# A change to a kernel

A Trainium2 kernel in Tile for eight cores. Each change is traced through the code before it is run; then its result is given, and at the end why.

## The inputs

From the reference program:

~~~python
D_MODEL = 1024
BATCH = 1
SEQ = 2048
DEPTH = 1
N_META = 16
HEAD_DIM = 64
N_HEADS = D_MODEL // HEAD_DIM
N_KV_HEADS = N_HEADS // 4
GQA_GROUP = N_HEADS // N_KV_HEADS
WINDOW = 128
ATTN_BLOCK = 128
ROPE_THETA = 500000.0
ROPE_DIM = HEAD_DIM // 4
ML_HEADS = 4
ML_V_DIM = D_MODEL // ML_HEADS
ML_QK_DIM = ML_V_DIM // 2
ML_CHUNK = 64
CONV_WIDTH = 4
RMS_EPS = 1e-6
LN_EPS = 1e-6
NEG_BIG = -1e30
ATTN_WIDTH = N_HEADS * HEAD_DIM
KV_WIDTH = N_KV_HEADS * HEAD_DIM
ML_QK_WIDTH = ML_HEADS * ML_QK_DIM
ML_WIDTH = ML_HEADS * ML_V_DIM
SPLIT_SIZES = (ATTN_WIDTH, KV_WIDTH, KV_WIDTH, ATTN_WIDTH,
               2 * ML_QK_WIDTH, ML_WIDTH, ML_HEADS, ML_HEADS, ML_WIDTH, ML_WIDTH,
               D_MODEL, D_MODEL)
IN_WIDTH = sum(SPLIT_SIZES)
SPLIT_POINTS = tuple(int(c) for c in np.cumsum(SPLIT_SIZES)[:-1])
kernel_name = "hybrid_swa_sink_mlstm_gated_merge"
_drawn_inputs = setup_float32
def setup_float32(seed: int = 0) -> dict:
    key = jax.random.key(0)
    ks = jax.random.split(key, 16)
    nrm = jax.random.normal
    x = nrm(ks[0], (BATCH, SEQ, D_MODEL), jnp.float32)
    meta_tokens = nrm(ks[1], (N_META, D_MODEL), jnp.float32)
    norm_pre = 1.0 + 0.01 * nrm(ks[2], (DEPTH, D_MODEL), jnp.float32)
    w_in = nrm(ks[3], (DEPTH, D_MODEL, IN_WIDTH), jnp.float32) * D_MODEL ** -0.5
    attn_sinks = 0.5 * nrm(ks[4], (DEPTH, N_HEADS), jnp.float32)
    conv_w = nrm(ks[5], (DEPTH, CONV_WIDTH, 2 * ML_QK_WIDTH), jnp.float32) * CONV_WIDTH ** -0.5
    conv_b = 0.01 * nrm(ks[6], (DEPTH, 2 * ML_QK_WIDTH), jnp.float32)
    i_bias = 0.1 * nrm(ks[7], (DEPTH, ML_HEADS), jnp.float32)
    f_bias = 3.0 + 3.0 * jax.random.uniform(ks[8], (DEPTH, ML_HEADS), jnp.float32)
    mlstm_gate_bias = jnp.concatenate([i_bias, f_bias], axis=-1)
    mlstm_head_norm = 1.0 + 0.01 * nrm(ks[9], (DEPTH, ML_WIDTH), jnp.float32)
    w_attn_out = nrm(ks[10], (DEPTH, ATTN_WIDTH, D_MODEL), jnp.float32) * ATTN_WIDTH ** -0.5
    w_mlstm_out = nrm(ks[11], (DEPTH, ML_WIDTH, D_MODEL), jnp.float32) * ML_WIDTH ** -0.5
    w_out = nrm(ks[12], (DEPTH, D_MODEL, D_MODEL), jnp.float32) * D_MODEL ** -0.5
    norm_post = 1.0 + 0.01 * nrm(ks[13], (DEPTH, D_MODEL), jnp.float32)
    return {"x": x, "meta_tokens": meta_tokens, "norm_pre": norm_pre, "w_in": w_in,
            "attn_sinks": attn_sinks, "conv_w": conv_w, "conv_b": conv_b,
            "mlstm_gate_bias": mlstm_gate_bias, "mlstm_head_norm": mlstm_head_norm,
            "w_attn_out": w_attn_out, "w_mlstm_out": w_mlstm_out, "w_out": w_out,
            "norm_post": norm_post}
def setup_float32(seed=0):
    import zlib
    import numpy as np
    out = dict(_drawn_inputs(seed))
    spreads = {}
    factors = {'norm_pre': 3.849,
     'attn_sinks': 64.0,
     'conv_b': 64.0,
     'mlstm_head_norm': 51.111,
     'norm_post': 43.069}
    for name, (base, spread) in spreads.items():
        noise = np.random.default_rng([zlib.crc32(name.encode()), seed]).standard_normal(out[name].shape)
        drawn = base * np.exp(spread * noise) if base else spread * noise
        out[name] = __import__('jax').numpy.asarray(drawn.astype(out[name].dtype))
    for name, factor in factors.items():
        out[name] = (out[name] * factor).astype(out[name].dtype)
    return out
def setup_inputs():
    return {k: jnp.asarray(v).astype(jnp.bfloat16) for k, v in setup_float32(0).items()}
~~~

## The kernel

This version passes the check below. Parts that the changes do not touch are left out, as marked.

~~~python
import contextlib
import numpy as np
import ml_dtypes
from concourse import bass, mybir
from concourse.libnrt import PhysicalAddress, get_dma_mask_from_physical, logical_to_physical_core_id
BF = mybir.dt.bfloat16
F32 = mybir.dt.float32
AF = mybir.ActivationFunctionType
ALU = mybir.AluOpType
AX = mybir.AxisListType
NPBF = ml_dtypes.bfloat16
D = 1024
NT = 400
M0, H0, O0 = 125, 141, 144
NK = NT - M0
C_AQ, C_AK, C_AV, C_AZ = 0, 1024, 1280, 1536
C_MQ, C_MK, C_MV, C_MI = 2560, 3072, 3584, 4608
C_MO, C_MZ, C_GA, C_GM = 4616, 5640, 6664, 7688
GROUPS = [list(range(8))]
HV = 129
P1 = 134
P2 = 132
NEG = -1e30
WB = (272, 275)
def input_shard_spec():
    return {}
def _tables():
    inv = (500000.0 ** (-np.arange(0, 16, 2, dtype=np.float32) / np.float32(16))).astype(np.float32)
    pc = np.zeros((8, 128, 2 * NT + WB[0] + WB[1]), np.float32)
    pc[:, :, 0:NT] = 1.0
    qi = np.arange(128)[:, None]
    kj = np.arange(256)[None, :]
    rel = qi + 128 - kj
    loc = (rel >= 0) & (rel < 128)
    for c in range(8):
        prev = 16 + 256 * c - 128 + np.arange(128)
        pos = np.concatenate([prev[:125], np.arange(16), prev[125:], 16 + 256 * c + np.arange(256)])
        pos = np.maximum(pos, 0).astype(np.float32)
        ang = (pos[None, :] * inv[:, None]).astype(np.float32)
        for h in range(2):
            for half in range(2):
# ... lines 42 to 57 left out
    cb = np.concatenate([np.eye(128, dtype=np.float32), rot], axis=1)
    trin = np.where(np.arange(128)[:, None] <= np.arange(128)[None, :], 0.0, 1e30)
    cf = np.concatenate([np.eye(128), trin], axis=1).astype(np.float32)
    sc = np.zeros((8, 128, 8), np.float32)
    for c in range(8):
        sc[c, :, 0] = 1.0 if c == 0 else 0.0
        sc[c, :, 1] = 0.0 if c == 0 else 1.0
        sc[c, :, 2 + c // 2] = 1.0
    sel4 = np.zeros((4, 4 * 128), np.float32)
    for h in range(4):
        sel4[h, h * 128 : (h + 1) * 128] = 1.0
    return pc, cb, cf, sc, sel4
def _route(arm, rank):
    phys = logical_to_physical_core_id(arm.logical - arm.logical % 8 + rank, arm.node_id_4)
    pa = PhysicalAddress.from_phys(phys, node_id=arm.node_id_4)
    return pa, get_dma_mask_from_physical(arm.pa.phys, phys)
def kernel(tc, ins, outs):
    nc = tc.nc
    V, S, G, T = nc.vector, nc.scalar, nc.gpsimd, nc.tensor
    out = outs[0]
    x = ins["x"]
    w_in = ins["w_in"]
    meta = ins["meta_tokens"]
    pc_np, cb_np, cf_np, sc_np, sel4_np = _tables()
    t_pc = nc.inline_tensor(pc_np.astype(NPBF), name="t_pc")
# ... lines 83 to 87 left out
    with contextlib.ExitStack() as st:
        cst = st.enter_context(tc.tile_pool(name="cst", bufs=1))
        act = st.enter_context(tc.tile_pool(name="act", bufs=1))
        big = st.enter_context(tc.tile_pool(name="big", bufs=1))
        wp = st.enter_context(tc.tile_pool(name="wp", bufs=5))
        wk = st.enter_context(tc.tile_pool(name="wk", bufs=2))
        pmm = st.enter_context(tc.tile_pool(name="pmm", bufs=3, space=bass.MemoryType.PSUM))
        pS = st.enter_context(tc.tile_pool(name="pS", bufs=2, space=bass.MemoryType.PSUM))
        pO = st.enter_context(tc.tile_pool(name="pO", bufs=1, space=bass.MemoryType.PSUM))
        ptp = st.enter_context(tc.tile_pool(name="ptp", bufs=2, space=bass.MemoryType.PSUM))
        xo = [act.tile([128, D], BF, name=f"xo{t}") for t in range(2)]
        xh = act.tile([128, D], BF, name="xh", tag="xh")
        xm = act.tile([16, D], BF, name="xm", tag="xm")
        pb = ((pid * 2 + 15) % 16) * 128
        cb = cst.tile([128, 256], BF, name="cb")
        idb, rot = cb[:, 0:128], cb[:, 128:256]
        cf = cst.tile([128, 256], F32, name="cf")
        idf, trin = cf[:, 0:128], cf[:, 128:256]
        sc = cst.tile([128, 8], F32, name="sc")
        par = cst.tile([56, 128], BF, name="par")
        gb = cst.tile([36, 1], BF, name="gb")
        V.memset(gb[:], 0.0)
        sink = cst.tile([128, 16], BF, name="sink")
        nc.sync.dma_start(out=xo[0][:], in_=x[0, bass.ds(pid * 256, 128), :])
        nc.sync.dma_start(out=xo[1][:], in_=x[0, bass.ds(pid * 256 + 128, 128), :])
        nc.scalar.dma_start(out=cb[:], in_=t_cb[:, :])
        nc.sync.dma_start(out=xh[0:125, :], in_=x[0, bass.ds(pb, 125), :])
        nc.scalar.dma_start(out=xh[125:128, :], in_=meta[0:3, :])
        nc.sync.dma_start(out=xm[13:16, :], in_=x[0, bass.ds(pb + 125, 3), :])
        nc.scalar.dma_start(out=xm[0:13, :], in_=meta[3:16, :])
        G.dma_start(out=par[0:8, :], in_=ins["norm_pre"][0, :].rearrange("(a b) -> a b", b=128))
        G.dma_start(out=par[8:40, :], in_=ins["conv_w"][0, :, :].rearrange("i (a b) -> (i a) b", b=128))
        G.dma_start(out=par[40:48, :], in_=ins["conv_b"][0, :].rearrange("(a b) -> a b", b=128))
        G.dma_start(out=par[48:56, :], in_=ins["mlstm_head_norm"][0, :].rearrange("(a b) -> a b", b=128))
        G.dma_start(out=gb[0:4, :], in_=ins["mlstm_gate_bias"][0, 0:4].unsqueeze(1))
        G.dma_start(out=gb[32:36, :], in_=ins["mlstm_gate_bias"][0, 4:8].unsqueeze(1))
        G.dma_start(out=sink[:], in_=ins["attn_sinks"][0, :].partition_broadcast(128))
        def load_w(src, c0, n, name):
            w = wp.tile([128, 8, n], BF, name=name, tag="w")
            nc.sync.dma_start(out=w[:], in_=src[0, :, c0 : c0 + n].rearrange("(k p) c -> p k c", p=128))
            return w
        wmv1 = load_w(w_in, C_MV + 512, 520, "wmv1")
        nc.sync.dma_start(out=sc[:], in_=t_sc[bass.ds(pid, 1), :, :].rearrange("a p f -> (a p) f"))
        nc.sync.dma_start(out=cf[:], in_=t_cf[:, :])
        wmk = load_w(w_in, C_MK, 512, "wmk")
        wmv0 = load_w(w_in, C_MV, 512, "wmv0")
        wmvs = act.tile([128, 8, 128], BF, name="wmvs", tag="gA")
# ... lines 135 to 137 left out
        sel4 = cst.tile([4, 512], F32, name="sel4")
        nc.sync.dma_start(out=sel4[:], in_=t_sel4[:, :])
        pcb = cst.tile([128, 2 * NT + WB[0] + WB[1]], BF, name="pcb")
        cosb, sinb = pcb[:, 0:NT], pcb[:, NT : 2 * NT]
        masks = (pcb[:, 2 * NT : 2 * NT + WB[0]], pcb[:, 2 * NT + WB[0] :])
        gpost = cst.tile([128, D], BF, name="gpost")
        wz = wk.tile([128, 512], BF, name="wz", tag="junk")
        V.memset(wz[:], 0.0)
        onec = cst.tile([128, 1], F32, name="onec")
        V.memset(onec[:], 1.0)
        lnw = wk.tile([128, 1], F32, name="lnw", tag="rs")
        S.activation(lnw[:], onec[:], AF.Exp)
        pw = pmm.tile([128, 512], F32, name="pw", tag="mm")
        for _ in range(14):
            T.matmul(pw[:], wz[:, 0:128], wz[:], start=True, stop=True)
        mhalf = cst.tile([128, 4], F32, name="mhalf")
        V.memset(mhalf[:], -0.5)
        ones_c = cst.tile([4, 128], F32, name="ones_c")
        V.memset(ones_c[:], 1.0)
        prm = cst.tile([128, 56], F32, name="prm")
        gpre, cvw, cvb, ghead = prm[:, 0:8], prm[:, 8:40], prm[:, 40:48], prm[:, 48:56]
        uT = act.tile([128, 8, NT], BF, name="uT")
        def norm_tile(xt, n):
            ss = wk.tile([128, 2], F32, name="ss")
            junk = wk.tile([128, D], BF, name="junk", tag="junk")
            S.activation(junk[:n, 0:512], xt[:n, 0:512], AF.Square, accum_out=ss[:n, 0:1])
            V.scalar_tensor_tensor(
                junk[:n, 512:], xt[:n, 512:], 1.0, xt[:n, 512:], ALU.mult, ALU.mult, accum_out=ss[:n, 1:2]
            )
            rs = wk.tile([128, 1], F32, name="rs")
            V.tensor_scalar(ss[:n, 0:1], ss[:n, 0:1], ss[:n, 1:2], D * 1e-6, ALU.add, ALU.add)
            G.tensor_tensor(rs[:n], ss[:n, 0:1], mhalf[:n, 0:1], ALU.pow)
            xs = wk.tile([128, D], BF, name="xs", tag="xs")
            V.tensor_scalar(xs[:n], xt[:n], rs[:n], D**0.5, ALU.mult, ALU.mult)
            pt = ptp.tile([128, 8, 128], BF, name="pt", tag="tp")
            for k in range(8):
                T.transpose(pt[:, k, 0:n], xs[:n, k * 128 : (k + 1) * 128], idb[0:n, 0:n])
            return pt
        def put_uT(pt, n, col):
            V.tensor_tensor(
                uT[:, :, col : col + n], pt[:, :, 0:n], gpre.unsqueeze(2).to_broadcast([128, 8, n]), ALU.mult
            )
        pt0 = norm_tile(xo[0], 128)
        pp = pO.tile([128, 56], BF, name="pp", tag="o")
        T.transpose(pp[:], par[:], idb[0:56, 0:56])
        V.tensor_copy(prm[:], pp[:])
        put_uT(pt0, 128, O0)
        put_uT(norm_tile(xo[1], 128), 128, O0 + 128)
        put_uT(norm_tile(xh, 128), 128, 0)
        put_uT(norm_tile(xm, 16), 16, 128)
        SQ = 0.25 * 128.0**-0.5
        cvqb = cst.tile([128, 4], F32, name="cvqb")
        V.tensor_scalar(cvqb[:], cvb[:, 0:4], SQ, None, ALU.mult)
        cvqw = cst.tile([128, 4, 4], F32, name="cvqw")
        V.tensor_scalar(cvqw[:], cvw.rearrange("p (i a) -> p i a", a=8)[:, :, 0:4], SQ, None, ALU.mult)
        gbf = cst.tile([36, 1], F32, name="gbf")
        V.tensor_copy(gbf[:], gb[:])
        hb = wk.tile([128, 8, 3], F32, name="hb")
        V.tensor_scalar(hb[:], uT[:, :, H0:O0], sc[:, 1:2], None, ALU.mult)
        V.scalar_tensor_tensor(uT[:, :, H0:O0], uT[:, :, H0 - 3 : H0], sc[:, 0:1], hb[:], ALU.mult, ALU.add)
        def projT(ps, w, lsl, c0, n):
            for k in range(8):
                T.matmul(ps, w[:, k, lsl], uT[:, k, c0 : c0 + n], start=(k == 0), stop=(k == 7))
        def projN(ps, t0, tn, w, csl):
            for k in range(8):
                T.matmul(ps, uT[:, k, t0 : t0 + tn], w[:, k, csl], start=(k == 0), stop=(k == 7))
        vx = act.tile([128, 2, 4, 2, 130], BF, name="vx")
        V.memset(vx[:, :, :, :, 128:130], 1.0)
        wg = cst.tile([128, 8, 36], BF, name="wg36")
        V.memset(wg[:], 0.0)
        V.tensor_copy(wg[:, :, 0:4], wmv1[:, :, 512:516])
        V.tensor_copy(wg[:, :, 32:36], wmv1[:, :, 516:520])
        def put_v(ci, w):
            for ti in range(2):
                ps = pmm.tile([128, 512], F32, name="ps", tag="mm")
                projN(ps[:], O0 + 128 * ti, 128, w, slice(0, 512))
                S.copy(
                    vx[:, ti, 2 * ci : 2 * ci + 2, :, 0:128], ps[:].rearrange("p (h u v) -> p h u v", h=2, u=2)
                )
        psg = pmm.tile([36, NK], F32, name="psg", tag="mm")
        projT(psg[:], wg, slice(0, 36), M0, NK)
        put_v(1, wmv1)
        rawk = act.tile([128, 4, 278], BF, name="rawk", tag="raw")
        V.memset(rawk[:, :, 0:3], 0.0)
        for h in range(4):
            ps = pmm.tile([128, 512], F32, name="ps", tag="mm")
            projT(ps[:, 0:NK], wmk, slice(h * 128, (h + 1) * 128), M0, NK)
            S.copy(rawk[:, h, 3:278], ps[:, 0:NK])
        put_v(0, wmv0)
        vms = act.tile([16, 130], BF, name="vms")
        V.memset(vms[:, 128:130], 1.0)
        psm = pmm.tile([128, 512], F32, name="ps", tag="mm")
        projN(psm[0:16, 0:128], M0, 16, wmvs, slice(0, 128))
        S.copy(vms[:, 0:128], psm[0:16, 0:128])
        rows = act.tile([4, 5, NK], F32, name="rows", tag="gB")
        li, fr, fa, lf, arow = (rows[:, i, :] for i in range(5))
        V.tensor_scalar(li, psg[0:4], gbf[0:4], None, ALU.add)
        V.tensor_scalar(fr, psg[32:36], gbf[32:36], None, ALU.add)
        V.scalar_tensor_tensor(fa, fr, -1.0, fr, ALU.mult, ALU.max)
        S.activation(fa, fa, AF.Exp, scale=-1.0)
        S.activation(fa, fa, AF.Ln, bias=1.0)
        V.scalar_tensor_tensor(lf, fr, 0.0, fa, ALU.min, ALU.subtract)
        R3 = act.tile([68, NK], F32, name="R3", tag="gC")
        V.memset(R3[:], 0.0)
        onesr = cst.tile([4, 256], F32, name="onesr")
        V.memset(onesr[:], 1.0)
        brow = act.tile([4, NK], F32, name="brow")
        crow = act.tile([4, NK], F32, name="crow")
        for c0, n in ((0, 16), (19, 256)):
            sl = slice(c0, c0 + n)
            V.tensor_tensor_scan(brow[:, sl], onesr[:, 0:n], lf[:, sl], 0.0, ALU.mult, ALU.add)
            V.tensor_tensor(arow[:, sl], li[:, sl], brow[:, sl], ALU.subtract)
            V.tensor_tensor_scan(crow[:, sl], arow[:, sl], arow[:, sl], -3.0e38, ALU.max, ALU.max)
            V.tensor_copy(R3[0:4, sl], arow[:, sl])
            V.tensor_copy(R3[32:36, sl], brow[:, sl])
            V.tensor_copy(R3[64:68, sl], crow[:, sl])
        pcol = pO.tile([128, 3, 68], F32, name="pcol", tag="o")
        for ti, (t0, tn) in enumerate(((19, 128), (147, 128), (0, 16))):
            T.transpose(pcol[:tn, ti, :], R3[:, t0 : t0 + tn], idf[0:68, 0:68])
        cols = act.tile([128, 3, 68], F32, name="cols")
        V.tensor_copy(cols[:, 0:2, :], pcol[:, 0:2, :])
        V.tensor_copy(cols[0:16, 2, :], pcol[0:16, 2, :])
        dg = act.tile([4, 16], F32, name="dg")
        V.tensor_scalar(dg[:, 0:4], idf[0:4, 0:4], crow[:, 274:275], None, ALU.mult)
        V.tensor_scalar(dg[:, 4:8], idf[0:4, 0:4], brow[:, 274:275], None, ALU.mult)
        V.tensor_scalar(dg[:, 8:12], idf[0:4, 0:4], crow[:, 15:16], 0.0, ALU.mult, ALU.max)
        V.tensor_scalar(dg[:, 12:16], idf[0:4, 0:4], brow[:, 15:16], None, ALU.mult)
        pab = pO.tile([128, 16], F32, name="pab", tag="o")
        T.matmul(pab[:], ones_c[:], dg[:], start=True, stop=True)
        AB = act.tile([128, 16], F32, name="AB")
        V.tensor_copy(AB[:], pab[:])
        wst = act.tile([128, 3, 4], F32, name="wst")
# ... lines 270 to 275 left out
        m0a = act.tile([128, 4], F32, name="m0a")
        V.tensor_tensor(m0a[:], AB[:, 8:12], AB[:, 12:16], ALU.add)
        V.tensor_tensor(m0a[:], m0a[:], sc[:, 2:6], ALU.mult)
        Mc = act.tile([128, 9], F32, name="Mc")
        V.tensor_reduce(Mc[:, 0:1], m0a[:], AX.X, ALU.add)
        kT = act.tile([128, 4, NK], BF, name="kT")
        cw = cvw.rearrange("p (i a) -> p i a", a=8)
        for h in range(4):
            acc = wk.tile([128, NK], F32, name="acc", tag="acc")
            acc2 = wk.tile([128, NK], F32, name="acc2", tag="acc2")
            G.tensor_scalar(
                acc[:], rawk[:, h, 0:275], cw[:, 0, 4 + h : 5 + h], cvb[:, 4 + h : 5 + h], ALU.mult, ALU.add
            )
            V.scalar_tensor_tensor(acc2[:], rawk[:, h, 1:276], cw[:, 1, 4 + h : 5 + h], acc[:], ALU.mult, ALU.add)
            V.scalar_tensor_tensor(acc[:], rawk[:, h, 2:277], cw[:, 2, 4 + h : 5 + h], acc2[:], ALU.mult, ALU.add)
            V.scalar_tensor_tensor(acc2[:], rawk[:, h, 3:278], cw[:, 3, 4 + h : 5 + h], acc[:], ALU.mult, ALU.add)
            th = wk.tile([128, NK], F32, name="th", tag="th")
            S.activation(th[:], acc2[:], AF.Tanh, scale=0.5)
            V.scalar_tensor_tensor(kT[:, h, :], th[:], 1.0, acc2[:], ALU.add, ALU.mult)
        kw = act.tile([128, 3, 4, 128], BF, name="kw", tag="kw")
        for ti, (c0, n) in enumerate(((19, 128), (147, 128), (0, 16))):
            pk = ptp.tile([128, 4, 128], BF, name="pk", tag="tp")
            for h in range(4):
                T.transpose(pk[:n, h, :], kT[:, h, c0 : c0 + n], idb)
            V.tensor_tensor(
                kw[:n, ti], pk[:n], wst[:n, ti, :].unsqueeze(2).to_broadcast([n, 4, 128]), ALU.mult
            )
        pay = act.tile([128, 8, P1], BF, name="pay", tag="pay")
        payf = pay[:].rearrange("p r f -> p (r f)").bitcast(F32).rearrange("p (h u f) -> p h u f", h=4, u=2)
        V.memset(payf[:, :, :, 64:65], 0.0)
        for h in range(4):
            pc = pO.tile([128, 2 * HV], F32, name="pc", tag="o")
# ... lines 308 to 312 left out
        pmt = pO.tile([128, HV], F32, name="pmt", tag="o")
        for h in range(4):
            T.matmul(pmt[:], kw[0:16, 2, h, :], vms[:, 0:HV], start=(h == 0), stop=(h == 3))
        Cs = act.tile([128, 8, HV], F32, name="Cs", tag="Cs")
        S.copy(Cs[:, 0, :], pmt[:])
        got = act.tile([128, 8, P1], BF, name="got", tag="got")
        with tc.collective(replica_groups=GROUPS, shared_outs=[got[:]], sems=1) as cc:
            (recv,) = cc.sems
            inc = cc.remote_dma_broadcast_einops(got[:], pay[:], remote_sem=recv, rearrange="R P S F -> S P R F")
# ... lines 322 to 324 left out
        kr = act.tile([128, 4, NT], BF, name="kr")
        def rope(dsts, src, cs, ncol):
            pr = pmm.tile([128, 512], F32, name="pr", tag="mm")
            T.matmul(pr[:, 0:ncol], rot, src, start=True, stop=True)
            tmp = wk.tile([128, NT], BF, name="rtmp", tag="rtmp")
            V.tensor_tensor(tmp[:, 0:ncol], pr[:, 0:ncol], sinb[:, cs : cs + ncol], ALU.mult)
            tmc = wk.tile([128, NT], BF, name="rtmc", tag="rtmc")
            G.tensor_tensor(tmc[:, 0:ncol], src, cosb[:, cs : cs + ncol], ALU.mult)
            for dst, rs_ in dsts:
                V.tensor_tensor(dst, tmc[rs_, 0:ncol], tmp[rs_, 0:ncol], ALU.add)
        lo, hi = slice(0, 64), slice(64, 128)
        for g2 in range(2):
            ps = pmm.tile([128, 512], F32, name="ps", tag="mm")
            projT(ps[:, 0:NT], wkv, slice(g2 * 128, (g2 + 1) * 128), 0, NT)
            ks = wk.tile([128, NT], BF, name="ks", tag="ks")
# ... lines 340 to 344 left out
        va = act.tile([128, 3, 256], BF, name="va", tag="xm")
        for ti, (t0, tn) in enumerate(((0, 125), (O0, 128), (O0 + 128, 128))):
            ps = pmm.tile([128, 512], F32, name="ps", tag="mm")
            projN(ps[:tn, 0:256], t0, tn, wkv, slice(256, 512))
            S.copy(va[:tn, ti, :], ps[:tn, 0:256])
        vaB = act.tile([128, 4, 2, 128], BF, name="vaB", tag="xh")
        G.memset(vaB[:], 0.0)
        psM = pmm.tile([128, 512], F32, name="ps", tag="mm")
# ... lines 353 to 360 left out
        qr = act.tile([128, 8, 256], BF, name="qr", tag="gA")
        for ct in range(8):
            ps = pmm.tile([128, 512], F32, name="ps", tag="mm")
            projT(ps[:, 0:256], wq[ct // 4], slice((ct % 4) * 128, (ct % 4 + 1) * 128), O0, 256)
            qs = wk.tile([128, 256], BF, name="qs", tag="qs")
            S.copy(qs[:], ps[:, 0:256])
            rope([(qr[:, ct, :], slice(0, 128))], qs[:], O0, 256)
        azs = act.tile([128, 8, 256], BF, name="azs", tag="gB")
        def silu2(dst, ps, n):
            th = wk.tile([128, 256], BF, name="thz", tag="thz")
            S.activation(th[:, 0:n], ps, AF.Tanh, scale=0.5)
            V.scalar_tensor_tensor(dst, th[:, 0:n], 1.0, ps, ALU.add, ALU.mult)
        waz = [load_w(w_in, C_AZ + 512 * i, 512, f"waz{i}") for i in range(2)]
        for ct in range(8):
            ps = pmm.tile([128, 512], F32, name="ps", tag="mm")
            projT(ps[:, 0:256], waz[ct // 4], slice((ct % 4) * 128, (ct % 4 + 1) * 128), O0, 256)
            silu2(azs[:, ct, :], ps[:, 0:256], 256)
        gotf = got[:].rearrange("p r f -> p (r f)").bitcast(F32).rearrange("p (r f) -> p r f", r=8)
        gA, gB = gotf[:, :, 65], gotf[:, :, 66]
        V.tensor_tensor_scan(Mc[:, 1:9], gA, gB, Mc[:, 0:1], ALU.max, ALU.add)
        w12 = act.tile([128, 2, 8], F32, name="w12")
        mxj = act.tile([128, 8], F32, name="mxj")
# ... lines 383 to 386 left out
        snd = act.tile([128, 8, P2], BF, name="snd", tag="pay")
# ... lines 388 to 390 left out
        for j in range(7):
            G.tensor_scalar(Cs[:, j + 1, :], got[:, j, 0:HV], w12[:, 1, j : j + 1], None, ALU.mult)
            V.scalar_tensor_tensor(
                Cs[:, j + 1, :], Cs[:, j, :], w12[:, 0, j : j + 1], Cs[:, j + 1, :], ALU.mult, ALU.add
            )
        S.copy(snd[:, :, 0:HV], Cs[:])
        cin = act.tile([128, 8, P2], BF, name="cin")
        with tc.collective(replica_groups=GROUPS, shared_outs=[cin[:]], sems=1) as cc:
            (recv,) = cc.sems
            inc = cc.remote_dma_broadcast_einops(cin[:], snd[:], remote_sem=recv, rearrange="R P S F -> S P R F")
            cc.wait_inc(recv, inc, acquire=[cin[:]])
        cinf = cin[:].rearrange("p r f -> p (r f)").bitcast(F32).rearrange("p (h u f) -> p h u f", h=4, u=2)
        atz = act.tile([128, 8, 256], BF, name="atz")
        nsink = cst.tile([128, 16], BF, name="nsink")
        V.tensor_scalar(nsink[:], sink[:], -1.0, None, ALU.mult)
        pMs = [act.tile([128, 4, 32], BF, name=f"pM{i}") for i in range(2)]
        for i in range(2):
            V.memset(pMs[i][:], 0.0)
        def att_scores(b, g):
            W = WB[b]
            k0 = 0 if b == 0 else M0
            bs = slice(b * 128, (b + 1) * 128)
            sm = wk.tile([128, 4, 276], F32, name="sm", tag="sm")
            mx = wk.tile([128, 4], F32, name="mx", tag="mx")
            for hd in range(4):
                ct = 2 * g + hd // 2
                hs_ = slice((hd % 2) * 64, (hd % 2) * 64 + 64)
                pss = pS.tile([128, 275], F32, name="pss", tag="s")
                T.matmul(pss[:, 0:W], qr[hs_, ct, bs], kr[hs_, g, k0 : k0 + W], start=True, stop=True)
                V.tensor_tensor_reduce(
                    sm[:, hd, 0:W], pss[:, 0:W], masks[b], 1.0, -3.0e38, ALU.add, ALU.max, mx[:, hd : hd + 1]
                )
            nm = wk.tile([128, 4], F32, name="nm", tag="nm")
            sk = sink[:, 4 * g : 4 * g + 4]
            V.scalar_tensor_tensor(nm[:], mx[:], -0.125, nsink[:, 4 * g : 4 * g + 4], ALU.mult, ALU.min)
            es = wk.tile([128, 4], F32, name="es", tag="es")
            V.tensor_tensor(es[:], sk, nm[:], ALU.add)
            return sm, nm, es
        def att_rest(b, g, sm, nm, es):
            W = WB[b]
            bs = slice(b * 128, (b + 1) * 128)
            chunks = ((125, 0, 0), (128, 144, 1)) if b == 0 else ((128, 19, 1), (128, 147, 2))
            mo = 125 if b == 0 else 0
            den = wk.tile([128, 4], F32, name="den", tag="den")
            p = wk.tile([128, 4, 276], BF, name="p", tag="p")
            S.activation(es[:], es[:], AF.Exp)
            for hd in range(4):
                S.activation(
                    p[:, hd, 0:W], sm[:, hd, 0:W], AF.Exp, bias=nm[:, hd : hd + 1], scale=0.125,
                    accum_out=den[:, hd : hd + 1],
                )
            V.tensor_tensor(den[:], den[:], es[:], ALU.add)
            rd = wk.tile([128, 4], F32, name="rd", tag="rd")
            V.reciprocal(rd[:], den[:])
            pM = pMs[g % 2]
            V.tensor_tensor(
                pM[:, :, 0:19], p[:, :, mo : mo + 19], rd[:].unsqueeze(2).to_broadcast([128, 4, 19]), ALU.mult
            )
            for hd in range(4):
                V.tensor_scalar(p[:, hd, 0:W], p[:, hd, 0:W], rd[:, hd : hd + 1], None, ALU.mult)
            pT = wk.tile([128, 9, 128], BF, name="pT", tag="pT")
            for kt, (n, c0, _) in enumerate(chunks):
                pl = ptp.tile([128, 8, 128], BF, name="pl", tag="tp")
                j = 0
                if kt == 0:
                    T.transpose(pl[:, 0, :], pM[:].rearrange("p h m -> p (h m)"), idb)
                    j = 1
                for hd in range(4):
                    T.transpose(pl[:, j + hd, :], p[:, hd, c0 : c0 + 128], idb)
                if kt == 0:
                    V.tensor_copy(pT[:, 0:5], pl[:, 0:5])
                else:
                    S.copy(pT[:, 5:9], pl[:, 0:4])
            po = pO.tile([128, 2, 128], F32, name="po", tag="o")
            vs = slice(g * 64, g * 64 + 64)
            for kt, (n, _, tv) in enumerate(chunks):
# ... lines 467 to 471 left out
                if kt == 0:
                    for c in range(2):
                        T.matmul(po[:, c, :], vaB[:, g, c, :], pT[:, 0, :], start=False, stop=False)
            V.tensor_tensor(atz[:, 2 * g : 2 * g + 2, bs], po[:], azs[:, 2 * g : 2 * g + 2, bs], ALU.mult)
        its = [(b, g) for b in range(2) for g in range(4)]
# ... lines 477 to 483 left out
        qT = act.tile([128, 4, 256], BF, name="qT")
        rawq = act.tile([128, 4, 260], BF, name="rawq", tag="raw")
        for h in range(4):
            ps = pmm.tile([128, 512], F32, name="ps", tag="mm")
            projT(ps[:, 0:259], wmq, slice(h * 128, (h + 1) * 128), H0, 259)
            S.copy(rawq[:, h, 0:259], ps[:, 0:259])
        for h in range(4):
            rq = rawq[:, h, :]
            a1 = wk.tile([128, 256], F32, name="a1", tag="acc")
            a2 = wk.tile([128, 256], F32, name="a2", tag="acc2")
# ... lines 494 to 497 left out
            th = wk.tile([128, NK], F32, name="th", tag="th")
            S.activation(th[:, 0:256], a2[:], AF.Tanh, scale=0.5 / SQ)
            V.scalar_tensor_tensor(qT[:, h, :], th[:, 0:256], 1.0, a2[:], ALU.add, ALU.mult)
        def gate(c0, name):
            tg = act.tile([128, 2, D], BF, name=name)
            for ci in range(2):
                w = load_w(w_in, c0 + 512 * ci, 512, f"w_{name}{ci}")
                for t in range(2):
                    ps = pmm.tile([128, 512], F32, name="ps", tag="mm")
                    projN(ps[:], O0 + 128 * t, 128, w, slice(0, 512))
                    S.activation(tg[:, t, ci * 512 : (ci + 1) * 512], ps[:], AF.Tanh, scale=0.5)
            return tg
        to = gate(C_MO, "to")
        mzs = act.tile([128, 8, 256], BF, name="mzs")
        wmz = [load_w(w_in, C_MZ + 512 * i, 512, f"wmz{i}") for i in range(2)]
        for ct in range(8):
            ps = pmm.tile([128, 512], F32, name="ps", tag="mm")
            projT(ps[:, 0:256], wmz[ct // 4], slice((ct % 4) * 128, (ct % 4 + 1) * 128), O0, 256)
            silu2(mzs[:, ct, :], ps[:, 0:256], 256)
            G.tensor_scalar(mzs[:, ct, :], mzs[:, ct, :], ghead[:, ct : ct + 1], None, ALU.mult)
        tga = gate(C_GA, "tga")
        tgm = gate(C_GM, "tgm")
        m_in = cinf[:, :, 0, 65]
        fl = act.tile([128, 2, 4], F32, name="fl")
        V.tensor_tensor(fl[:], cols[:, 0:2, 64:68], m_in.unsqueeze(1).to_broadcast([128, 2, 4]), ALU.max)
        V.tensor_tensor(fl[:], fl[:], cols[:, 0:2, 32:36], ALU.add)
        V.tensor_scalar(fl[:], fl[:], -1.0, 80.0, ALU.mult, ALU.min)
        S.activation(fl[:], fl[:], AF.Exp)
        g0 = act.tile([128, 4, 256], F32, name="g0", tag="gA")
        qw = act.tile([128, 4, 256], BF, name="qw", tag="kw")
        for h in range(4):
            rb = pS.tile([128, 256], F32, name="rb", tag="s")
            T.matmul(rb[:], sel4[:, h * 128 : (h + 1) * 128], crow[:, 19:275], start=True, stop=True)
            mi = m_in[:, h : h + 1]
            V.tensor_scalar(g0[:, h, :], rb[:], mi, None, ALU.max)
            wi = wk.tile([128, 256], BF, name="wi", tag="qs")
            S.activation(wi[:], g0[:, h, :], AF.Exp, bias=mi, scale=-1.0)
            V.tensor_tensor(qw[:, h, :], qT[:, h, :], wi[:], ALU.mult)
        hmz = act.tile([128, 8, 256], BF, name="hmz")
        d8 = act.tile([128, 2, 4], F32, name="d8")
        mv = act.tile([128, 2, 4, 2], F32, name="mv")
        for t in range(2):
            ts_ = slice(t * 128, (t + 1) * 128)
            z4 = act.tile([128, 4, 256], BF, name=f"z4{t}", tag=("pay", "got")[t])
            for h in range(4):
                sT = []
                for s_ in range(t + 1):
                    a_s = cols[:, s_, h : h + 1]
                    ga_ = wk.tile([128, 128], F32, name="ga_", tag="ga")
                    if s_ == t:
                        V.scalar_tensor_tensor(ga_[:], g0[:, h, ts_], a_s, trin, ALU.max, ALU.add)
                    else:
                        V.tensor_scalar(ga_[:], g0[:, h, ts_], a_s, None, ALU.max)
                    dT = wk.tile([128, 128], BF, name="dT", tag="dT")
                    S.activation(dT[:], ga_[:], AF.Exp, bias=a_s, scale=-1.0)
                    pq = pS.tile([128, 128], F32, name="pq", tag="s")
                    T.matmul(
                        pq[:], kT[:, h, 19 + 128 * s_ : 147 + 128 * s_], qT[:, h, ts_], start=True, stop=True
                    )
                    sm_ = wk.tile([128, 128], BF, name=f"sT{s_}", tag=f"sT{s_}")
                    V.tensor_tensor(sm_[:], pq[:], dT[:], ALU.mult)
                    sT.append(sm_)
                pn = pO.tile([128, 2 * HV], F32, name="pn", tag="o")
                T.matmul(pn[:], qw[:, h, ts_], cin[:, 2 * h : 2 * h + 2, 0:HV], start=True, stop=False)
                for s_ in range(t + 1):
                    T.matmul(pn[:], sT[s_][:], vx[:, s_, h, :, 0:HV], start=False, stop=(s_ == t))
                pn2 = pn[:].rearrange("p (u v) -> p u v", u=2)
                S.activation(d8[:, t, h : h + 1], pn[:, 128:129], AF.Abs)
# ... lines 566 to 570 left out
                bs6 = wk.tile([128, 6], F32, name="bs6", tag="bs6")
                V.bn_stats(bs6[:], z4[:, h, :])
                V.bn_aggr(mv[:, t, h, :], bs6[:])
            r = wk.tile([128, 4], F32, name="r", tag="r4")
            V.tensor_tensor(d8[:, t], d8[:, t], fl[:, t], ALU.max)
            V.reciprocal(r[:], d8[:, t])
            vr = wk.tile([128, 4], F32, name="vr", tag="vr4")
            V.tensor_tensor(vr[:], mv[:, t, :, 1], r[:], ALU.mult)
            V.tensor_tensor(vr[:], vr[:], r[:], ALU.mult)
            V.tensor_scalar(vr[:], vr[:], 4e-6, None, ALU.add)
            rs4 = wk.tile([128, 4], F32, name="rs4", tag="rs4")
            G.tensor_tensor(rs4[:], vr[:], mhalf[:, 0:4], ALU.pow)
            V.tensor_tensor(rs4[:], rs4[:], r[:], ALU.mult)
            hn = wk.tile([128, D], BF, name="hn", tag="xs")
# ... lines 585 to 589 left out
            ph = ptp.tile([128, 8, 128], BF, name="ph", tag="tp")
            for ct in range(8):
                T.transpose(ph[:, ct, :], hn[:, ct * 128 : (ct + 1) * 128], idb)
            V.tensor_tensor(hmz[:, :, ts_], ph[:], mzs[:, :, ts_], ALU.mult)
        nc.sync.dma_start(out=gpost[:], in_=ins["norm_post"][0, :].partition_broadcast(128))
        m1 = act.tile([128, 2, D], BF, name="m1", tag="gB")
        def ynat(src, w, t):
            ps = pmm.tile([128, 512], F32, name="ps", tag="mm")
            for k in range(8):
                T.matmul(ps[:], src[:, k, t * 128 : (t + 1) * 128], w[:, k, :], start=(k == 0), stop=(k == 7))
            return ps
        for half in range(2):
            w = load_w(ins["w_attn_out"], 512 * half, 512, f"wao{half}")
            for t in range(2):
                ps = ynat(atz, w, t)
                hs = slice(half * 512, (half + 1) * 512)
                V.scalar_tensor_tensor(m1[:, t, hs], tga[:, t, hs], 1.0, ps[:], ALU.add, ALU.mult)
        wym = [load_w(ins["w_mlstm_out"], 512 * i, 512, f"wym{i}") for i in range(2)]
        wo = [load_w(ins["w_out"], 512 * i, 512, f"wout{i}") for i in range(2)]
        mgT = act.tile([128, 8, 256], BF, name="mgT", tag="Cs")
        allo = [big.tile([128, 7, n], BF, name=f"allo{i}") for i, n in enumerate((D, 512, 512))]
        for i, n in enumerate((D, 512, 512)):
            for r in range(7):
                G.tensor_copy(
                    allo[i][:, r, :].bitcast(F32), cin[:, 0, 0:2].bitcast(F32).to_broadcast([128, n // 2])
                )
        def finish_mm(t):
            ts_ = slice(t * 128, (t + 1) * 128)
            pg = ptp.tile([128, 8, 128], BF, name="pg", tag="tp")
            for half in range(2):
                hs = slice(half * 512, (half + 1) * 512)
                ps = ynat(hmz, wym[half], t)
                tm = wk.tile([128, 512], BF, name="tm", tag="tm")
                V.scalar_tensor_tensor(tm[:], tgm[:, t, hs], 1.0, ps[:], ALU.add, ALU.mult)
                V.tensor_tensor(tm[:], tm[:], m1[:, t, hs], ALU.add)
                for c in range(4):
                    T.transpose(pg[:, half * 4 + c, :], tm[:, c * 128 : (c + 1) * 128], idb)
                S.copy(mgT[:, half * 4 : half * 4 + 4, ts_], pg[:, half * 4 : half * 4 + 4, :])
            return [ynat(mgT, wo[half], t) for half in range(2)]
        def finish_norm(t, pys):
            ssp = wk.tile([128, 2], F32, name="ssp", tag="ssp")
            ygs = []
            for half in range(2):
                hs = slice(half * 512, (half + 1) * 512)
                jk = wk.tile([128, 512], BF, name="jk", tag="junk")
                S.activation(jk[:], pys[half][:], AF.Square, accum_out=ssp[:, half : half + 1])
                yg = wk.tile([128, 512], F32, name="yg", tag="xs")
                V.tensor_tensor(yg[:], pys[half][:], gpost[:, hs], ALU.mult)
                ygs.append(yg)
            s1 = wk.tile([128, 1], F32, name="s1", tag="s1")
            V.tensor_tensor(s1[:], ssp[:, 0:1], ssp[:, 1:2], ALU.add)
            V.tensor_scalar(s1[:], s1[:], 1.0 / D, 16e-6, ALU.mult, ALU.add)
            rp = wk.tile([128, 1], F32, name="rp", tag="rp")
            G.tensor_tensor(rp[:], s1[:], mhalf[:, 0:1], ALU.pow)
            ots = [act.tile([128, 512], BF, name=f"ot{t}{half}", tag=f"ot{t}{half}") for half in range(2)]
            ya = wk.tile([128, 512], BF, name="ya", tag="tm")
# ... lines 646 to 653 left out
        with tc.collective(replica_groups=GROUPS, shared_outs=[a[:] for a in allo], sems=3) as cc:
            def send(parts):
                for arm in tc.SwitchCoreId([mybir.EngineType.Pool], n=128):
                    rank = arm.logical % 8
# ... lines 658 to 685 left out
~~~

## The check

Each version is built for the chip and then run in the instruction-level simulator with its race detector on. The run must end, and the outputs must be finite and agree with the reference within bounds. A version can fail by a data race, a semaphore race, a deadlock, NaN or inf, wrong values, a read of memory that it has not written, or a refusal by the build. The simulator fills memory that was never written with NaN and refuses most reads of bytes that still belong to an earlier tile. Tile gives a tile its slot at its first write; tiles of one tag take their slots in the order in which the code first writes them, while other ready work may be reordered; a deadlock over slots is found when the kernel is built. The race detector takes semaphore waits and drains, with what follows from them, as order. Queue order serves between TensorE's matmuls and transposes, except in the row-tile case below; on another engine it does not order a compute instruction's write after an earlier compute instruction's read, whatever the distance. It also counts as data races, when nothing orders them, two engines on one PSUM bank and 32-partition quadrant, reads included; two matmuls from different row tiles of one tiling mode into one bank and quadrant; and two Pool instructions in which different Q7 cores both read or both write the same 16 partitions, the cores being counted from each operand's start partition. A wait on an engine's compute instruction covers its earlier compute instructions. Most reads of SBUF or PSUM bytes last written under another tensor's name are refused, padding included.

## Change 1, to the kernel above

~~~diff
--- before.py
+++ after.py
@@ -104,7 +104,8 @@
         cf = cst.tile([128, 256], F32, name="cf")
         idf, trin = cf[:, 0:128], cf[:, 128:256]
         sc = cst.tile([128, 8], F32, name="sc")
-        par = cst.tile([56, 128], BF, name="par")
+        parA = cst.tile([8, 128], BF, name="parA")
+        par = cst.tile([48, 128], BF, name="par")
         gb = cst.tile([36, 1], BF, name="gb")
         V.memset(gb[:], 0.0)
         sink = cst.tile([128, 16], BF, name="sink")
@@ -115,10 +116,10 @@
         nc.scalar.dma_start(out=xh[125:128, :], in_=meta[0:3, :])
         nc.sync.dma_start(out=xm[13:16, :], in_=x[0, bass.ds(pb + 125, 3), :])
         nc.scalar.dma_start(out=xm[0:13, :], in_=meta[3:16, :])
-        G.dma_start(out=par[0:8, :], in_=ins["norm_pre"][0, :].rearrange("(a b) -> a b", b=128))
-        G.dma_start(out=par[8:40, :], in_=ins["conv_w"][0, :, :].rearrange("i (a b) -> (i a) b", b=128))
-        G.dma_start(out=par[40:48, :], in_=ins["conv_b"][0, :].rearrange("(a b) -> a b", b=128))
-        G.dma_start(out=par[48:56, :], in_=ins["mlstm_head_norm"][0, :].rearrange("(a b) -> a b", b=128))
+        G.dma_start(out=parA[:], in_=ins["norm_pre"][0, :].rearrange("(a b) -> a b", b=128))
+        G.dma_start(out=par[0:32, :], in_=ins["conv_w"][0, :, :].rearrange("i (a b) -> (i a) b", b=128))
+        G.dma_start(out=par[32:40, :], in_=ins["conv_b"][0, :].rearrange("(a b) -> a b", b=128))
+        G.dma_start(out=par[40:48, :], in_=ins["mlstm_head_norm"][0, :].rearrange("(a b) -> a b", b=128))
         G.dma_start(out=gb[0:4, :], in_=ins["mlstm_gate_bias"][0, 0:4].unsqueeze(1))
         G.dma_start(out=gb[32:36, :], in_=ins["mlstm_gate_bias"][0, 4:8].unsqueeze(1))
         G.dma_start(out=sink[:], in_=ins["attn_sinks"][0, :].partition_broadcast(128))
@@ -154,37 +155,68 @@
         V.memset(mhalf[:], -0.5)
         ones_c = cst.tile([4, 128], F32, name="ones_c")
         V.memset(ones_c[:], 1.0)
-        prm = cst.tile([128, 56], F32, name="prm")
-        gpre, cvw, cvb, ghead = prm[:, 0:8], prm[:, 8:40], prm[:, 40:48], prm[:, 48:56]
+        gpre = cst.tile([128, 8], F32, name="gpre")
+        prm = cst.tile([128, 48], F32, name="prm")
+        cvw, cvb, ghead = prm[:, 0:32], prm[:, 32:40], prm[:, 40:48]
         uT = act.tile([128, 8, NT], BF, name="uT")
-        def norm_tile(xt, n):
-            ss = wk.tile([128, 2], F32, name="ss")
+        def n_stat(xt, n, split):
+            ss = wk.tile([128, 2], F32, name="ss", bufs=4)
             junk = wk.tile([128, D], BF, name="junk", tag="junk")
-            S.activation(junk[:n, 0:512], xt[:n, 0:512], AF.Square, accum_out=ss[:n, 0:1])
-            V.scalar_tensor_tensor(
-                junk[:n, 512:], xt[:n, 512:], 1.0, xt[:n, 512:], ALU.mult, ALU.mult, accum_out=ss[:n, 1:2]
-            )
-            rs = wk.tile([128, 1], F32, name="rs")
-            V.tensor_scalar(ss[:n, 0:1], ss[:n, 0:1], ss[:n, 1:2], D * 1e-6, ALU.add, ALU.add)
+            c = 512 if split else D
+            S.activation(junk[:n, 0:c], xt[:n, 0:c], AF.Square, accum_out=ss[:n, 0:1])
+            if split:
+                V.scalar_tensor_tensor(
+                    junk[:n, 512:], xt[:n, 512:], 1.0, xt[:n, 512:], ALU.mult, ALU.mult, accum_out=ss[:n, 1:2]
+                )
+            return ss
+        def n_rs(ss, n, split):
+            rs = wk.tile([128, 1], F32, name="rs", bufs=4)
+            if split:
+                V.tensor_scalar(ss[:n, 0:1], ss[:n, 0:1], ss[:n, 1:2], D * 1e-6, ALU.add, ALU.add)
+            else:
+                V.tensor_scalar(ss[:n, 0:1], ss[:n, 0:1], D * 1e-6, None, ALU.add)
             G.tensor_tensor(rs[:n], ss[:n, 0:1], mhalf[:n, 0:1], ALU.pow)
+            return rs
+        def n_xs(xt, n, rs):
             xs = wk.tile([128, D], BF, name="xs", tag="xs")
             V.tensor_scalar(xs[:n], xt[:n], rs[:n], D**0.5, ALU.mult, ALU.mult)
             pt = ptp.tile([128, 8, 128], BF, name="pt", tag="tp")
             for k in range(8):
                 T.transpose(pt[:, k, 0:n], xs[:n, k * 128 : (k + 1) * 128], idb[0:n, 0:n])
             return pt
-        def put_uT(pt, n, col):
-            V.tensor_tensor(
-                uT[:, :, col : col + n], pt[:, :, 0:n], gpre.unsqueeze(2).to_broadcast([128, 8, n]), ALU.mult
+        def n_put(pt, n, col, kd):
+            last = V.tensor_tensor(
+                uT[:, 0:kd, col : col + n], pt[:, 0:kd, 0:n],
+                gpre[:, 0:kd].unsqueeze(2).to_broadcast([128, kd, n]), ALU.mult,
             )
-        pt0 = norm_tile(xo[0], 128)
-        pp = pO.tile([128, 56], BF, name="pp", tag="o")
-        T.transpose(pp[:], par[:], idb[0:56, 0:56])
+            for k in range(kd, 8):
+                S.activation(uT[:, k, col : col + n], pt[:, k, 0:n], AF.Copy, scale=gpre[:, k : k + 1])
+            return last
+        with tc.manual_schedule(engines={mybir.EngineType.DVE, mybir.EngineType.Activation, mybir.EngineType.Pool}):
+            s0 = n_stat(xo[0], 128, True)
+            r0 = n_rs(s0, 128, True)
+            s1 = n_stat(xo[1], 128, True)
+            r1 = n_rs(s1, 128, True)
+            pp0 = pO.tile([128, 8], BF, name="pp0", tag="o")
+            T.transpose(pp0[:], parA[:], idb[0:8, 0:8])
+            V.tensor_copy(gpre[:], pp0[:])
+            p0 = n_xs(xo[0], 128, r0)
+            sh = n_stat(xh, 128, False)
+            rh = n_rs(sh, 128, False)
+            p1 = n_xs(xo[1], 128, r1)
+            s_m = n_stat(xm, 16, False)
+            n_put(p0, 128, O0, 5)
+            rm = n_rs(s_m, 16, False)
+            ph_ = n_xs(xh, 128, rh)
+            n_put(p1, 128, O0 + 128, 5)
+            pm0 = n_xs(xm, 16, rm)
+            n_put(ph_, 128, 0, 5)
+            last_put = n_put(pm0, 16, 128, 8)
+        late = tc.issue_after(last_put)
+        late.__enter__()
+        pp = pO.tile([128, 48], BF, name="pp", tag="o")
+        T.transpose(pp[:], par[:], idb[0:48, 0:48])
         V.tensor_copy(prm[:], pp[:])
-        put_uT(pt0, 128, O0)
-        put_uT(norm_tile(xo[1], 128), 128, O0 + 128)
-        put_uT(norm_tile(xh, 128), 128, 0)
-        put_uT(norm_tile(xm, 16), 16, 128)
         SQ = 0.25 * 128.0**-0.5
         cvqb = cst.tile([128, 4], F32, name="cvqb")
         V.tensor_scalar(cvqb[:], cvb[:, 0:4], SQ, None, ALU.mult)
@@ -195,6 +227,13 @@
         hb = wk.tile([128, 8, 3], F32, name="hb")
         V.tensor_scalar(hb[:], uT[:, :, H0:O0], sc[:, 1:2], None, ALU.mult)
         V.scalar_tensor_tensor(uT[:, :, H0:O0], uT[:, :, H0 - 3 : H0], sc[:, 0:1], hb[:], ALU.mult, ALU.add)
+        wg = cst.tile([128, 8, 36], BF, name="wg36")
+        V.memset(wg[:], 0.0)
+        V.tensor_copy(wg[:, :, 0:4], wmv1[:, :, 512:516])
+        V.tensor_copy(wg[:, :, 32:36], wmv1[:, :, 516:520])
+        nsink = cst.tile([128, 16], BF, name="nsink")
+        V.tensor_scalar(nsink[:], sink[:], -1.0, None, ALU.mult)
+        late.__exit__(None, None, None)
         def projT(ps, w, lsl, c0, n):
             for k in range(8):
                 T.matmul(ps, w[:, k, lsl], uT[:, k, c0 : c0 + n], start=(k == 0), stop=(k == 7))
@@ -203,10 +242,6 @@
                 T.matmul(ps, uT[:, k, t0 : t0 + tn], w[:, k, csl], start=(k == 0), stop=(k == 7))
         vx = act.tile([128, 2, 4, 2, 130], BF, name="vx")
         V.memset(vx[:, :, :, :, 128:130], 1.0)
-        wg = cst.tile([128, 8, 36], BF, name="wg36")
-        V.memset(wg[:], 0.0)
-        V.tensor_copy(wg[:, :, 0:4], wmv1[:, :, 512:516])
-        V.tensor_copy(wg[:, :, 32:36], wmv1[:, :, 516:520])
         def put_v(ci, w):
             for ti in range(2):
                 ps = pmm.tile([128, 512], F32, name="ps", tag="mm")
@@ -214,9 +249,9 @@
                 S.copy(
                     vx[:, ti, 2 * ci : 2 * ci + 2, :, 0:128], ps[:].rearrange("p (h u v) -> p h u v", h=2, u=2)
                 )
+        put_v(1, wmv1)
         psg = pmm.tile([36, NK], F32, name="psg", tag="mm")
         projT(psg[:], wg, slice(0, 36), M0, NK)
-        put_v(1, wmv1)
         rawk = act.tile([128, 4, 278], BF, name="rawk", tag="raw")
         V.memset(rawk[:, :, 0:3], 0.0)
         for h in range(4):
@@ -401,8 +436,6 @@
             cc.wait_inc(recv, inc, acquire=[cin[:]])
         cinf = cin[:].rearrange("p r f -> p (r f)").bitcast(F32).rearrange("p (h u f) -> p h u f", h=4, u=2)
         atz = act.tile([128, 8, 256], BF, name="atz")
-        nsink = cst.tile([128, 16], BF, name="nsink")
-        V.tensor_scalar(nsink[:], sink[:], -1.0, None, ALU.mult)
         pMs = [act.tile([128, 4, 32], BF, name=f"pM{i}") for i in range(2)]
         for i in range(2):
             V.memset(pMs[i][:], 0.0)
~~~

### Trace

1. Hunks in order.
- `par` splits into `parA` [8,128] and `par` [48,128]; the four GpSimd DMAs move to `parA[:]`, `par[0:32]`, `par[32:40]`, `par[40:48]`.
- `gpre` becomes its own [128,8] tile; `prm` is [128,48] with `cvw` 0:32, `cvb` 32:40, `ghead` 40:48.
- `norm_tile` splits into `n_stat`, `n_rs`, `n_xs`; tags `ss` and `rs` get `bufs=4`; `split=False` squares all 1024 columns on ScalarE.
- `put_uT` becomes `n_put`: VectorE handles k below `kd`, ScalarE the rest; both read `pt` (tag `tp`, PSUM).
- A `manual_schedule` block covers DVE, Activation and Pool; `pp0` joins tag `o`; `issue_after(last_put)` wraps the next block.
- `wg` and `nsink` move into that block; `put_v(1, wmv1)` moves ahead of `psg`.

2. Parameter indices. `conv_w` gives 4×8 = 32 rows, `conv_b` 8, `mlstm_head_norm` 8: 48 rows, all written by the three DMAs. The transpose with `idb[0:48, 0:48]` gives `pp` [128,48], copied to `prm`. The views 0:32, 32:40, 40:48 match the row ranges. `parA` is written whole, transposed into `pp0` [128,8] with an even count of bf16 columns, and copied to `gpre` before the first `n_put`. Every parameter has a writer ahead of its first reader.

3. Tag `rs` in pool `wk` (`bufs=2`). An unchanged line comes first: `lnw = wk.tile([128, 1], F32, name="lnw", tag="rs")`, with no `bufs`, so it takes the pool's 2. The new line is `rs = wk.tile([128, 1], F32, name="rs", bufs=4)`. It has no `tag`, so its tag is the default, the name `rs`. Before the change both tiles asked for 2 slots under `rs`; that sharing is why `lnw` names the tag. Now one tag has two slot counts, 2 from `lnw` and then 4 from `r0`. Can a tag hold both? Tiles of one tag share a single set of slots, so the two requests contradict each other. The Trainium skill does not say how such a conflict is resolved. Either the builder rejects the second declaration, or it adopts one count. The conflict arises at the first `n_rs` call, during tracing and before any scheduling. For `ss`, no other printed tile uses that name or tag (`ssp` is separate), so its `bufs=4` stands alone.

4. Would the schedule survive if `rs` kept 2 slots? First writes go `lnw`, `r0`, `r1`, `rh`, `rm`. `lnw` has no reader and frees after its Exp. `r1` takes the slot of `lnw`. `rh` needs `r0` released; its reader `xs` in `n_xs(xo[0])` precedes `n_rs(sh)` in the code. `rm` needs `r1` released; `n_xs(xo[1])` is traced before `n_rs(s_m)`. Neither count produces a cycle, so only the acceptance of the declaration is at stake.

5. Tag `junk`, 2 slots: `wz`, then the junk tiles of s0, s1, sh and s_m. The s0 tile takes the free slot. The s1 tile waits for the writers of s0's tile or for the 14 warm-up matmuls that read `wz`, which depend only on a memset. The sh tile waits for the writers of s0's or s1's tile or for the warm-up matmuls, all earlier in the code. The chain runs forward only.

6. Tag `tp`, 2 slots; each `pt` is 8×128×2 = 2048 bytes, one bank. First writes: p0, p1, ph_, pm0.
- DVE order: xs0, add(sh), xs1, put(p0), add(s_m), xs(xh), put(p1), xs(xm), put(ph_), put(pm0).
- ACT order: four Squares, then three copies each for p0, p1 and ph_.
- ph_ needs p0 released: put(p0) and its three copies come earlier on both queues.
- pm0 needs p1 released: put(p1) and its copies depend on the p1 transposes and on `gpre`, all earlier in the code.
- Tag `xs`: the xh tile needs the p0 transposes done, the xm tile needs the p1 transposes done, and neither waits on later DVE work.
No slot cycle appears.

7. `split=False` path. `ss[:n, 1:2]` is never written here, and the else branch reads only `ss[:n, 0:1]`. The Square covers `0:c` with c = 1024, so the sum equals the old two-part sum. For `xm`, n = 16 rows, all loaded by the two DMAs into 0:13 and 13:16.

8. Two engines on one bank. With `kd=5`, VectorE reads `pt[:, 0:5]` and ScalarE reads `pt[:, 5]`, `pt[:, 6]`, `pt[:, 7]`: the same bank and all four quadrants. The Trainium skill, PSUM — Partial Sum Buffer, states that a ScalarE read and a VectorE read of one bank and quadrant collide even on disjoint columns, so a semaphore is required. Tile serialises two engines on the same bank of one tensor. The passing code relies on that in `silu2`, but there a data dependency also orders the pair; here no data edge exists unless the writes to `uT` supply one. Does the serialisation hold inside `manual_schedule`? The block names engines whose order is fixed, and nothing printed turns off dependency tracking, unlike a critical section. The race remains possible, not shown.

9. ScalarE operands. `AF.Copy` with `scale=gpre[:, k : k + 1]` uses an fp32 [128,1] pointer in SBUF, a PSUM bf16 input and an SBUF bf16 output. The Trainium skill, ScalarE activation tables, notes that Copy gets special operand handling in the compiler back end, and that per-partition scale pointers are generally accepted. It does not say whether Copy takes one. This is a second, smaller build risk. For pm0, `range(8, 8)` is empty and VectorE writes all eight k.

10. `uT` coverage: columns 144:272, 272:400, 0:128 and 128:144, each for k 0 to 7. The `hb` lines read 141:144 and 138:141, written by `last_put`, which precedes them by data and by the `issue_after` edge.

11. Late block and tag `o` (1 slot). `pp` waits for `pp0` to be released by the `gpre` copy, which is early. The edges point from later DVE instructions back to `last_put`, and `last_put` depends on none of them. `wg` reads `wmv1`, whose load is traced earlier; `nsink` reads the DMA-written `sink`. `put_v(1, wmv1)` and `psg` swap first-write order on tag `mm` (3 slots); `psg` stays live until `li` and `fr` are formed, leaving 2 slots rotating as before. SBUF growth is a few hundred bytes per partition.

12. Partly left out are `_tables`, `att_rest`, `att_scores`, `finish_mm`, `finish_norm` and `send`; the diff does not touch them.

13. Weighing. Values, coverage and slot orders all close. Met first, at trace time and on every schedule, is the tag `rs` declared with 2 slots by `lnw` and with 4 by `n_rs`. Next is the Copy with a pointer scale, also a build matter. Last is the unsynchronised-by-data pair of reads on `pt`, which would be a bank race only if the build goes through and the serialisation lapses. The forecast is a refusal by the build over the conflicting slot counts of tag `rs`; if one count is silently adopted, a pass is the next likeliest result.

Verdict before the run: the build refuses it (chance of passing: 30 in 100).

### Result

The version was refused by the build.

~~~text
AssertionError: In a pool, same tags must have the same bufs, align_bytes and offset, but bufs 4 != 2 or align_bytes 32 != 32 or offset None != None for rs
~~~

## Trying a fix

Step 3 already found this fault: "bufs 4 != 2 ... for rs" sets `n_rs`, with `bufs=4`, against `lnw`, which took the 2 of `wk`. Both can ask for 4. Likely hidden behind it, `issue_after(last_put)` gets the builder's wrapper where it needs the instruction, `last_put.ins`.

~~~diff
--- before.py
+++ after.py
@@ -147,5 +147,5 @@
         onec = cst.tile([128, 1], F32, name="onec")
         V.memset(onec[:], 1.0)
-        lnw = wk.tile([128, 1], F32, name="lnw", tag="rs")
+        lnw = wk.tile([128, 1], F32, name="lnw", tag="rs", bufs=4)
         S.activation(lnw[:], onec[:], AF.Exp)
         pw = pmm.tile([128, 512], F32, name="pw", tag="mm")
@@ -213,5 +213,5 @@
             n_put(ph_, 128, 0, 5)
             last_put = n_put(pm0, 16, 128, 8)
-        late = tc.issue_after(last_put)
+        late = tc.issue_after(last_put.ins)
         late.__enter__()
         pp = pO.tile([128, 48], BF, name="pp", tag="o")
~~~

Both declarations of `rs` now ask for 4 slots, which meets the assertion; `rm` reuses the slot of `lnw`, whose Exp is early. `issue_after` receives the instruction itself, and its edges run only from later VectorE instructions back to `last_put`, so they close no cycle. The fixed order of three engines remains a risk, as does the spelling `ins`. Slot orders and indices closed in the trace, so a pass is likelier. Chance of passing: 74 in 100.

The patched version was refused by the build.

~~~text
ValueError: Not enough space for pool "wk" with 44.375 kb per partition, max_allocated=0 in MemoryType.SB. There was 44.15625 kb per partition left
Pool allocated at kernel.py:93
~~~

### A second try, on top of the first

The cause given for the first try was right: the message on `rs` is gone, and a space fault that it hid now shows. Pool `wk` needs 44.375 kb per partition and 44.15625 are left, 0.21875 kb or 224 bytes too few. The new tile `parA` in `cst` costs 256 bytes; `gpre` takes 32 and `prm` gives 32 back; four slots instead of two for `ss` and `rs` cost 64 each. That growth of 384 bytes exceeds the 160 that were free. The line that tips it is `parA = cst.tile(...)`. The repair has to free at least 224 bytes with both parameter tiles kept. `parA` and `par` are read only by one early transpose each, so both can lie in the two 256-byte slots of tag `dT`, whose tiles come much later.

~~~diff
--- before.py
+++ after.py
@@ -105,6 +105,6 @@
         idf, trin = cf[:, 0:128], cf[:, 128:256]
         sc = cst.tile([128, 8], F32, name="sc")
-        parA = cst.tile([8, 128], BF, name="parA")
-        par = cst.tile([48, 128], BF, name="par")
+        parA = wk.tile([8, 128], BF, name="parA", tag="dT")
+        par = wk.tile([48, 128], BF, name="par", tag="dT")
         gb = cst.tile([36, 1], BF, name="gb")
         V.memset(gb[:], 0.0)
~~~

`cst` shrinks by 512 bytes and `wk` keeps its size, so the 224 missing bytes are covered with 288 to spare. The first two `dT` tiles wait for the transposes of `parA` and `par`, which depend on nothing later, so no slot cycle forms; each `dT` tile is written whole before it is read. What remains is a fault in the fixed order of three engines or in the shared reads of `pt`. Chance of passing: 77 in 100.

The patched version passed the check.

The pass confirms that the space fault was the last one the check reports; the patched version was not run on a chip. The patch cures it for the check and keeps the whole change. It only makes the first two `dT` tiles wait for two early transposes. That no other tile uses `dT` was read from the printed lines alone; parts of the kernel are left out. Moving `parA` alone would have freed 256 bytes, enough for the missing 224. No printed run tests `last_put.ins` alone, so its need is not proven.

## Why change 1 failed

The rule on `rs` comes from the first message: in one pool, tiles of one tag must have the same `bufs`, `align_bytes` and `offset`. Before the change, neither `lnw` nor the `rs` tile in `norm_tile` gave a `bufs`, so both took the pool's.

The second rule comes from the message on space: all slots of all tags of a pool must fit in what the other pools leave per partition. Before the change the kernel fitted by a small margin.

On a chip. The build refuses this version, so no program exists and nothing reaches a chip.

The trace in hindsight. Step 3 decided it, and the result settles the doubt left there: the builder rejects the second declaration and adopts neither count. Step 12 is false in part: `att_scores` and `finish_mm` are printed whole, not partly left out; this had no bearing on the verdict. Step 11 put the SBUF growth at a few hundred bytes, which is right, but never set it against the space left, and so missed the second fault. The patched version keeps the Copy with `scale=gpre[:, k : k + 1]` and the `kd` = 5 split of reads on `pt`, so the risks of steps 8 and 9 raise no refusal or race in the check. Step 8 rested on a guess about `manual_schedule`; steps 10 and 11 took the `issue_after(last_put)` edge as given, but no printed message shows whether that spelling is accepted, and the patched version writes `last_put.ins` there.

To carry over. When a change gives a tile its own `bufs=`, search the same pool for every tile with that tag, whether set by `tag=` or taken from the name, unchanged lines included; the build requires all of them to ask for the same count. Then add up the bytes of the new tiles and slots and ask whether they still fit.
